# A change to a kernel

A Trainium2 kernel in Tile. Each change is traced through the code before it is run; then its result is given, and at the end why.

## The inputs

From the reference program:

~~~python
D_MODEL = 1024
BATCH = 1
SEQ = 1024
DEPTH = 2
GRID_W = 64
CTX_LEN = 256
HEAD_DIM = 64
Q_BLOCK = 128
WINDOW = 128
ROPE_THETA = 10000.0
EPS = 1e-6
NEG_INF = -1e30
A_Q_HEADS = 8
A_KV_HEADS = 2
A_GROUP = A_Q_HEADS // A_KV_HEADS
B_HEADS = 8
B_Q_RANK = 256
B_KV_RANK = 128
B_NOPE = 64
B_ROPE = 32
B_V = 64
C_Q_HEADS = 8
C_KV_HEADS = 2
C_GROUP = C_Q_HEADS // C_KV_HEADS
D_HEADS = 4
D_V = 2 * HEAD_DIM
EVEN_SIZES = (A_Q_HEADS * HEAD_DIM, A_KV_HEADS * HEAD_DIM, A_KV_HEADS * HEAD_DIM, B_Q_RANK, B_KV_RANK, B_ROPE)
ODD_SIZES = (C_Q_HEADS * HEAD_DIM, C_KV_HEADS * HEAD_DIM, C_KV_HEADS * HEAD_DIM,
             D_HEADS * 2 * HEAD_DIM, D_HEADS * 2 * HEAD_DIM, D_HEADS * D_V)
EVEN_IN = sum(EVEN_SIZES)
ODD_IN = sum(ODD_SIZES)
MIX_WIDTH = A_Q_HEADS * HEAD_DIM + B_HEADS * B_V
FFN_HIDDEN = -(-8 * D_MODEL // (3 * 256)) * 256
N_EVEN = (DEPTH + 1) // 2
N_ODD = DEPTH // 2
kernel_name = "hybrid_diffusion_prefix_trunk"
_drawn_inputs = setup_inputs
def setup_inputs(seed: int = 0) -> dict:
    key = jax.random.key(seed)
    ks = jax.random.split(key, 24)
    D = D_MODEL
    def nrm(k, shape, scale):
        return jax.random.normal(k, shape, jnp.float32) * scale
    return {
        "x": nrm(ks[0], (BATCH, SEQ, D), 1.0),
        "c": nrm(ks[1], (BATCH, D), 1.0),
        "ctx": nrm(ks[2], (BATCH, CTX_LEN, D), 1.0),
        "c_ctx": nrm(ks[3], (D,), 1.0),
        "ada_w": nrm(ks[4], (DEPTH, D, 6 * D), 0.5 * D ** -0.5),
        "ada_b": nrm(ks[5], (DEPTH, 6 * D), 0.02),
        "norm_g": 1.0 + nrm(ks[6], (DEPTH, 4, D), 0.1),
        "ffn_w_in": nrm(ks[7], (DEPTH, D, 2 * FFN_HIDDEN), D ** -0.5),
        "ffn_w_out": nrm(ks[8], (DEPTH, FFN_HIDDEN, D), FFN_HIDDEN ** -0.5),
        "ev_w_in": nrm(ks[9], (N_EVEN, D, EVEN_IN), D ** -0.5),
        "ev_sink": nrm(ks[10], (N_EVEN, A_Q_HEADS), 0.5),
        "ev_q_norm": 1.0 + nrm(ks[11], (N_EVEN, B_Q_RANK), 0.1),
        "ev_w_uq": nrm(ks[12], (N_EVEN, B_Q_RANK, B_HEADS * (B_NOPE + B_ROPE)), B_Q_RANK ** -0.5),
        "ev_kv_norm": 1.0 + nrm(ks[13], (N_EVEN, B_KV_RANK), 0.1),
        "ev_w_ukv": nrm(ks[14], (N_EVEN, B_KV_RANK, B_HEADS * (B_NOPE + B_V)), B_KV_RANK ** -0.5),
        "ev_w_out": nrm(ks[15], (N_EVEN, MIX_WIDTH, D), MIX_WIDTH ** -0.5),
        "od_w_in": nrm(ks[16], (N_ODD, D, ODD_IN), D ** -0.5),
        "od_qk_norm": 1.0 + nrm(ks[17], (N_ODD, 2, HEAD_DIM), 0.1),
        "od_lambda": nrm(ks[18], (N_ODD, 4, HEAD_DIM), 0.1),
        "od_subln": 1.0 + nrm(ks[19], (N_ODD, D_V), 0.1),
        "od_w_out": nrm(ks[20], (N_ODD, MIX_WIDTH, D), MIX_WIDTH ** -0.5),
    }
def setup_inputs(seed=0):
    import zlib
    import numpy as np
    out = dict(_drawn_inputs(seed))
    spreads = {}
    factors = {'ev_sink': 8.0, 'ev_q_norm': 6.746, 'od_qk_norm': 8.0, 'od_subln': 4.178}
    for name, (base, spread) in spreads.items():
        noise = np.random.default_rng([zlib.crc32(name.encode()), seed]).standard_normal(out[name].shape)
        drawn = base * np.exp(spread * noise) if base else spread * noise
        out[name] = __import__('jax').numpy.asarray(drawn.astype(out[name].dtype))
    for name, factor in factors.items():
        out[name] = (out[name] * factor).astype(out[name].dtype)
    return out
~~~

## The kernel

This version passes the check below. Parts that the changes do not touch are left out, as marked.

~~~python
import math
from collections import deque
from contextlib import ExitStack
import numpy as np
import concourse.bass as bass
import concourse.tile as tile
from concourse import mybir
F32 = mybir.dt.float32
F32R = mybir.dt.float32r
I32 = mybir.dt.int32
AF = mybir.ActivationFunctionType
ALU = mybir.AluOpType
AX = mybir.AxisListType
P = 128
D = 1024
KT = D // P
SEQ = 1024
CTX = 256
TOK = SEQ + CTX
HID = 2816
NJ = HID // P
EPS = 1e-6
NEG = -1e30
GRID_W = 64
LAM_INIT = 0.8 - 0.6 * math.exp(-0.3)
# ... lines 26 to 32 stand in the diff
class FM:
    def __init__(self, pr, n, dt):
        self.n = n
        self.per = 1024 // n
        self.tiles = [pr.T(dt) for _ in range(KT // self.per)]
    def __getitem__(self, kt):
        o = (kt % self.per) * self.n
        return self.tiles[kt // self.per][:, o:o + self.n]
class Prog:
    def __init__(self, ctx, nc, tc, d, out):
        self.nc, self.tc, self.d, self.out = nc, tc, d, out
        self.cp = ctx.enter_context(tc.tile_pool(name="cp", bufs=1))
        self.sp = ctx.enter_context(tc.tile_pool(name="sp", bufs=24))
        self.tp = ctx.enter_context(tc.tile_pool(name="tp", bufs=44))
        self.up = ctx.enter_context(tc.tile_pool(name="up", bufs=13))
        self.pb = ctx.enter_context(tc.tile_pool(name="pb", bufs=8, space=bass.MemoryType.PSUM))
        self.dp = ctx.enter_context(tc.tile_pool(name="dp", bufs=1, space=bass.MemoryType.DRAM))
        self.count = 0
        self.bg = []
        self.seq = deque()
        self.slow = deque()
        self.late = deque()
        self.stored = {}
    def nm(self, s):
        self.count += 1
        return f"{s}{self.count}"
    def T(self, dt=F32):
        return self.tp.tile([P, 1024], dt, tag="T", name=self.nm("T"))
    def U(self, dt=F32):
        return self.up.tile([P, 512], dt, tag="U", name=self.nm("U"))
    def S(self):
        return self.sp.tile([P, 16], F32, tag="S", name=self.nm("S"))
    def b(self):
        return self.pb.tile([P, 512], F32, tag="b", name=self.nm("b"))
    def dram(self, shape, dt=F32R):
        return self.dp.tile(shape, dt, name=self.nm("scr"))
    def load(self, dst, src):
# ... lines 70 to 82 stand in the diff
    def drain(self):
        while self.bg or self.seq:
            self.tick()
    def drain_slow(self):
        while self.slow:
            self.run(self.slow.popleft())
    def defer(self, f, after):
        self.late.append([after, f])
    def age(self):
        for e in self.late:
            e[0] -= 1
        while self.late and self.late[0][0] <= 0:
            self.late.popleft()[1]()
    def flush(self):
        while self.late:
            self.late.popleft()[1]()
    @staticmethod
    def run(gen):
        for _ in gen:
            pass
    def tt(self, o, a, b, op, eng=None):
        (eng or self.nc.vector).tensor_tensor(out=o, in0=a, in1=b, op=op)
    def sub(self, o, a, b):
        self.tt(o, a, b, ALU.subtract)
    def mul(self, o, a, b):
        self.tt(o, a, b, ALU.mult)
    def add(self, o, a, b):
        self.tt(o, a, b, ALU.add)
    def ts(self, o, a, s1, s2=None, op0=ALU.mult, op1=ALU.add, eng=None):
        if s2 is None:
            (eng or self.nc.vector).tensor_scalar(out=o, in0=a, scalar1=s1, scalar2=None, op0=op0)
        else:
# ... lines 115 to 122 left out
    def mm3(self, ps, terms):
        n = len(terms)
        for i, (wh, wl, xh, xl) in enumerate(terms):
# ... lines 126 to 136 left out
    def setup(self):
# ... lines 138 to 140 left out
        self.ident = self.cp.tile([P, P], F32, name="ident")
        self.load(self.ident, d["ident"])
# ... lines 143 to 149 left out
        self.silc = self.cp.tile([P, KT, 32], F32, name="silc")
# ... lines 151 to 155 left out
    def g_ada(self, l, g, ahead=2):
        nc, d = self.nc, self.d
        ws = {}
        def load(kt):
            ws[kt] = [self.T(), self.T()]
            for i in range(2):
                c0 = g * 2048 + i * 1024
                self.load(ws[kt][i], d["ada_w"][l, kt * P:(kt + 1) * P, c0:c0 + 1024])
        for kt in range(ahead):
            load(kt)
            if ahead < KT:
                yield
        yield
        ps = self.b()
        for kt in range(KT):
            if kt + ahead < KT:
                load(kt + ahead)
            for q in range(4):
                self.mm(ps[32 * q:32 * q + 32, :], self.silc[:, kt, :],
                        ws[kt][q // 2][:, (q % 2) * 512:(q % 2) * 512 + 512], kt == 0, kt == KT - 1)
            del ws[kt]
            yield
        sb = self.U()
        nc.scalar.copy(sb, ps)
        yield
        ps = self.b()
        for b in range(4):
            nc.tensor.transpose(ps[:, b * P:(b + 1) * P], sb[:, b * P:(b + 1) * P], self.ident)
        mv = self.mod[l][:, g * 16:(g + 1) * 16, :].rearrange("p (q b) v -> p b q v", q=4)
        pv = ps.rearrange("p (b q r) -> p b q r", b=4, q=4)[:, :, :, 0:2]
        c0 = C_AB + l * 48 + g * 16
        bv = self.par[:, c0:c0 + 16].rearrange("p (q b) -> p b q", q=4).unsqueeze(3).to_broadcast([P, 4, 4, 2])
        for b in range(4):
            self.add(mv[:, b], pv[:, b], bv[:, b])
        self.derive(l, g)
    def derive(self, l, g):
        def gain(i):
            c0 = C_NG + (l * 4 + i) * 8
            return self.par[:, c0:c0 + 8].unsqueeze(2).to_broadcast([P, 8, 2])
        m, dr = self.mod[l], self.der[l]
        if g == 0:
            self.stt(dr[:, 0], m[:, 8:16, :], 1.0, gain(0), ALU.add, ALU.mult)
        if g == 1:
            self.mul(dr[:, 1], m[:, 16:24, :], gain(1))
        if g == 2:
            self.stt(dr[:, 2], m[:, 32:40, :], 1.0, gain(2), ALU.add, ALU.mult)
            self.mul(dr[:, 3], m[:, 40:48, :], gain(3))
    def rstd(self, acc, n, dim, g=1):
        nc = self.nc
        nt = n // P
        w = nt * g
        ones = self.ones[:, 0:1] if g == 1 else self.ones[:, 1:3]
        ps = self.b()
        for t in range(nt):
            self.mm(ps[:, t * g:(t + 1) * g], acc[:, t * P:(t + 1) * P], ones, True, True)
        v, y, a = self.S(), self.S(), self.S()
        v, y, a = v[:, :w], y[:, :w], a[:, :w]
        gp = nc.gpsimd
        self.ts(v, ps[:, :w], 1.0 / dim, EPS)
        self.ts(y.bitcast(I32), v.bitcast(I32), -0.5, 1597463007.0)
        for _ in range(3):
            self.tt(a, y, y, ALU.mult, eng=gp)
            self.tt(a, a, v, ALU.mult, eng=gp)
# ... lines 219 to 234 stand in the diff
        if first:
            self.nc.scalar.activation(acc[:, :n], x, AF.Square)
        else:
            t = self.U()
            self.nc.scalar.activation(t[:, :n], x, AF.Square)
            self.tt(acc[:, :n], acc[:, :n], t[:, :n], ALU.add, eng=self.nc.gpsimd)
    def sumsq(self, x, n, kts=KT):
        acc = self.U()
        for kt in range(kts):
            self.sq_add(acc, x[kt], n, kt == 0)
        return acc
    def g_modnorm(self, x, n, A, Bv, put, acc=None):
        nc = self.nc
        if acc is None:
            acc = self.sumsq(x, n)
            yield
        cols = self.rstd(acc, n, D)
        yield
        rb = self.bcast(cols)
        hi, lo = FM(self, n, F32R), FM(self, n, F32R)
        for kt in range(KT):
            t = self.U()[:, :n]
            self.stt(t, x[kt], A(kt), rb[:, :n])
            nc.scalar.activation(hi[kt], t, AF.Identity, bias=Bv(kt))
            self.stt(lo[kt], t, Bv(kt), f32(hi[kt]), ALU.add, ALU.subtract)
            if kt % 2:
                yield
        put((hi, lo))
    def g_residual(self, y, acc, src, G, acc2):
        n = y.n
        cols = self.rstd(acc, n, D)
        xs = []
# ... lines 267 to 272 left out
        yield
        rb = self.bcast(cols)
        for i in range(len(y.tiles)):
            if i + 1 < len(y.tiles):
                fetch(i + 1)
            for j in range(y.per):
                kt = i * y.per + j
                self.stt(y[kt], y[kt], G(kt), rb[:, :n])
                self.add(y[kt], y[kt], xs[i][:, j * n:(j + 1) * n])
                if acc2 is not None:
                    self.sq_add(acc2, y[kt], n, kt == 0)
                if kt % 2:
                    yield
# ... lines 286 to 291 left out
    def load_fm(self, src, c):
        n = CHUNKS[c][1]
        x = FM(self, n, F32)
        for i, t in enumerate(x.tiles):
# ... lines 296 to 299 left out
    def store_fm(self, dst, x):
        n = x.n
        for i, t in enumerate(x.tiles):
# ... lines 303 to 305 left out
    def rope(self, q, cos, sin, half, rows=P, n=512):
        mask = [(i + half) % (2 * half) + (i // (2 * half)) * 2 * half for i in range(32)]
        s = self.U()
# ... lines 309 to 316 left out
    def split_out(self, q, dst, c, r0):
        t0, n = CHUNKS[c]
        rows = q.shape[0]
# ... lines 320 to 322 left out
    def proj(self, wsrc, order, h, evac, ahead=3):
        return Proj(self, wsrc, order, h, evac, ahead)
    def run_jobs(self, jobs):
        jobs = list(jobs)
        pv = deque()
        jobs[0].load()
        exps = []
        def turn(score, work):
            mx = score() if score else None
            todo = [pv.popleft() for _ in range(min(work, len(pv)))]
# ... lines 333 to 336 left out
            for i, (pre, main) in enumerate(todo):
                if i:
                    pre()
                main()
# ... lines 341 to 344 left out
        due = deque()
        for k, job in enumerate(jobs[:-1]):
            due.append((starts[k + 1] + jobs[k + 1].npieces() - 1 + job.delay(), job))
        slot = 0
        for idx, job in enumerate(jobs):
            if idx + 1 < len(jobs):
                jobs[idx + 1].load()
            for pieces, ex in job.s_steps():
                n = len(pieces)
                for i, piece in enumerate(pieces):
                    for e in exps[len(exps) * i // n:len(exps) * (i + 1) // n]:
                        e()
                    if due and due[0][0] <= slot:
                        pv.extend(due.popleft()[1].pv_steps())
                    left = max((due[0][0] if due else starts[-1]) - slot, 1)
                    turn(piece, min(2, (len(pv) + left // 2) // left))
                    slot += 1
                    self.tick()
                exps = ex
        owner = jobs[-1]
        for _, j in due:
            pv.extend(j.pv_steps())
        for e in exps:
            e()
        pv.extend(owner.pv_steps())
        while pv:
            turn(None, 1)
            self.tick()
        self.flush()
class Proj:
    def __init__(self, pr, wsrc, order, h, evac, ahead):
        self.pr, self.wsrc, self.order, self.h, self.evac, self.ahead = pr, wsrc, order, h, evac, ahead
        self.first = list(dict.fromkeys(i for i, _ in order))
        self.raws, self.conv = {}, {}
        self.started = False
    def fetch(self, k):
        if k < len(self.first):
            i = self.first[k]
            self.raws[i] = self.pr.T()
            self.pr.load(self.raws[i][:, :self.wsrc[i].shape[1]], self.wsrc[i])
    def cv(self, k):
        if k < len(self.first):
            i = self.first[k]
            if i not in self.conv:
                self.conv[i] = self.pr.wsplit(self.raws.pop(i), self.wsrc[i].shape[1])
    def load(self):
        self.started = True
        for k in range(self.ahead):
            self.fetch(k)
    def start(self):
        if not self.started:
            self.load()
        self.cv(0)
    def run(self, mid=None):
        pr, order = self.pr, self.order
        self.start()
        last = {i: k for k, (i, _) in enumerate(order)}
        seen = 0
        for k, (i, c) in enumerate(order):
            pr.until(lambda: c in self.h)
            if mid and k == mid[0]:
                mid[1]()
            if i in self.first[seen:seen + 1]:
                seen += 1
                self.fetch(seen + self.ahead - 1)
            if k + 1 < len(order) and order[k + 1][0] in self.first[seen:seen + 1]:
                self.cv(seen)
            wh, wl = self.conv[i]
            m = self.wsrc[i].shape[1] // KT
            n = CHUNKS[c][1]
            hi, lo = self.h[c]
            ps = pr.b()
            pr.mm3(ps[:m, :n], [(wh[:, q * m:(q + 1) * m], wl[:, q * m:(q + 1) * m], hi[q], lo[q])
                                for q in range(KT)])
# ... lines 419 to 425 stand in the diff
        self.passes, self.vt, self.loadf, self.epi = passes, vt, loadf, epi
        self.sinks, self.local, self.neglam, self.rout = sinks, local, neglam, rout
    def load(self):
        if self.loadf:
            self.loadf()
    def npieces(self):
        return 2 if self.local is not None else 3 if self.full else 1
    def nslots(self):
        return self.nq * self.npieces() * (1 if self.neglam is None else 2)
    def delay(self):
        return 0 if self.neglam is None else DLAG * 3
    def s_steps(self):
        pr = self.pr
        self.pb = []
        self.pc = pr.T() if self.local is None else None
        self.z = pr.S()
        self.r = pr.S()
        self.neg = pr.S()
        self.mx = pr.S()
        for h, q0, q1 in self.sinks:
            c = C_SINK + h
            pr.nc.gpsimd.tensor_copy(self.mx[:, 4 * q0 + 2:4 * q1:4],
                                     pr.par[:, c:c + 1].to_broadcast([P, q1 - q0]))
        if self.local is not None:
            return [self.s_local(qi) for qi in range(self.nq)]
        return [self.scores(si, qi) for qi in range(self.nq) for si in range(1 if self.neglam is None else 2)]
    def mms(self, si, qi, kind, a, b):
        pr = self.pr
        s = pr.b()[:, :b - a]
        passes = self.passes(si, qi)
        for pi, (lq, rk) in enumerate(passes):
            pr.mm(s, lq, rk(kind, a, b), pi == 0, pi == len(passes) - 1)
        return s
    def scores(self, si, qi):
        pr, nc = self.pr, self.pr.nc
# ... lines 461 to 480 left out
        def ex(i):
            kind, a, b = parts[i]
            if i == 0:
                if self.neglam is not None:
# ... lines 485 to 493 left out
                else:
                    own["x"], own["c"] = pr.T(), pr.U()[:, :256]
# ... lines 496 to 504 left out
        pr, nc = self.pr, self.pr.nc
# ... lines 506 to 513 left out
        pr.tt(pb, pb, pb1, ALU.add, eng=nc.gpsimd)
        pr.stt(pc, pc1, s[:, 11:12], pc, ALU.mult, ALU.add)
    def sums(self):
        pr, nc = self.pr, self.pr.nc
        nq, r = self.nq, self.r
        if self.neglam is None:
            w = 3 if self.full else 1 if self.local is None else 2
# ... lines 521 to 531 left out
    def recip(self):
        src = self.r[:, 4:4 + self.nq]
        dst = self.rout if self.rout is not None else self.r[:, :self.nq]
        if len(dst.shape) == 3:
            src = src.rearrange("p (a b) -> p a b", a=dst.shape[1])
        self.pr.nc.vector.reciprocal(out=dst, in_=src)
    def s_local(self, qi):
        pr, nc = self.pr, self.pr.nc
        i = self.local + qi
# ... lines 541 to 545 left out
        def local():
# ... lines 547 to 550 left out
                out=pb[:, 256:256 + w], in0=s, in1=pr.mask[:, mc:mc + w], scale=1.0, scalar=-3.0e38,
                op0=ALU.add, op1=ALU.max, accum_out=m[:, 0:1])
        def context():
            s = st["c"] = self.mms(0, qi, "c", 0, 256)
            def mx():
                nc.vector.tensor_reduce(out=m[:, 1:2], in_=s, axis=AX.X, op=ALU.max)
                nc.vector.tensor_reduce(out=neg, in_=m, axis=AX.X, op=ALU.max, negate=True)
            return mx
        def ex(k):
            pb = self.pb[qi]
            src, dst = (pb[:, 256:256 + w],) * 2 if k == 0 else (st.pop("c"), pb[:, 0:256])
            nc.scalar.activation(dst, src, AF.Exp, bias=neg, accum_out=z[:, k:k + 1])
        return [local, context], [lambda: ex(0), lambda: ex(1)]
    def pcol(self, qi, kt):
        if self.local is None:
            if kt >= 8:
                o = qi * 256 + (kt - 8) * P
                return self.pc[:, o:o + P]
            return self.pb[qi][:, kt * P:(kt + 1) * P]
        lo = max(self.local + qi - 1, 0)
        o = (kt - 8) * P if kt >= 8 else 256 + (kt - lo) * P
        return self.pb[qi][:, o:o + P]
    def keys(self):
        if self.local is not None:
            ks = []
            for kt in range(8):
                qs = [q for q in range(self.nq) if abs(self.local + q - kt) <= 1]
                if qs:
                    ks.append((kt, qs[0], qs[-1] + 1))
            return ks + [(8, 0, self.nq), (9, 0, self.nq)]
        return [(kt, 0, self.nq) for kt in (range(10) if self.full else (8, 9))]
    def pv_steps(self):
# ... lines 583 to 588 stand in the diff
            pt = pr.b()
            for q in range(q0, q1):
                nc.tensor.transpose(pt[:, q * P:(q + 1) * P], self.pcol(q, kt), pr.ident)
            a, b = q0 * P, q1 * P
            hi, lo = pr.U(F32R), pr.U(F32R)
            nc.scalar.copy(hi[:, a:b], pt[:, a:b])
            st[j] = (hi[:, a:b], lo[:, a:b], pt[:, a:b])
        def low(j):
            hi, lo, pt = st[j]
            pr.sub(lo, pt, f32(hi))
            st[j] = (hi, lo)
        def pv(j):
            kt, q0, q1 = ks[j]
            hi, lo = st.pop(j)
            if j == 0:
                st["o"] = pr.b()
            vs = self.vt(kt)
            for v, which, a, b in vs:
                a, b = max(a, q0), min(b, q1)
                o, s = st["o"][:, a * P:b * P], slice((a - q0) * P, (b - q0) * P)
                ps = (hi,) if which == "h" else (hi, lo)
                for p in ps:
                    pr.mm(o, v, p[:, s], not st["begun"], j == n - 1 and p is ps[-1])
                    st["begun"] = True
        def pre(j):
            if 1 <= j <= n:
                low(j - 1)
        def main(j):
            if j < n:
# ... lines 618 to 630 stand in the diff
    tabA = [pr.T(), pr.T()]
    tabB = [pr.T(), pr.T()]
    pr.tab = {"A": tabA, "B": tabB}
    VA = [pr.T(F32R) for _ in range(5)]
    va = lambda kt: VA[kt // 2][:, (kt % 2) * 512:(kt % 2) * 512 + 384]
    cq, cqn, ckvn = {}, {}, {}
    def rope(q, c, which, half, rows=P):
        if c != "c":
            n = CHUNKS[c][1]
            cs, sn = pr.tabs(which, c, rows)
            pr.rope(q, cs, sn, half, rows, n)
    def norm_split(x, kts, n, dim, col, put):
        acc = pr.sumsq(x, n, kts)
        yield
        cols = pr.rstd(acc, n, dim)
        yield
        rb = pr.bcast(cols)
        out = []
        w = kts * n
        if 2 * w <= 1024:
            t = pr.T(F32R)
            his, los = t[:, :w], t[:, w:2 * w]
        else:
            his, los = pr.T(F32R), pr.T(F32R)
        for kt in range(kts):
            hi, lo = his[:, kt * n:(kt + 1) * n], los[:, kt * n:(kt + 1) * n]
            g = pr.par[:, col + kt:col + kt + 1]
            pr.stt(x[kt], x[kt], g, rb[:, :n])
            pr.split(x[kt], hi, lo)
            out.append((hi, lo))
        put(out)
    def evac(i, c, ps):
        t0, n = CHUNKS[c]
        if i < 4:
            q = pr.U()[:, :n]
# ... lines 666 to 668 left out
        elif i == 4:
            q = pr.U()[:, :n]
# ... lines 671 to 673 left out
        elif i == 5:
            v = pr.U()[:, :n]
            nc.scalar.copy(v, ps)
            pt = pr.b()
            for t in range(n // P):
                nc.tensor.transpose(pt[:, t * P:(t + 1) * P], v[:, t * P:(t + 1) * P], pr.ident)
# ... lines 680 to 692 left out
        elif i == 8:
            x = pr.U()[:, :n]
            nc.scalar.copy(x, ps)
            pr.bg.append(norm_split([x], 1, n, 128, C_KVN, lambda o: ckvn.__setitem__(c, o)))
        else:
            q = pr.U()[:32, :n]
# ... lines 699 to 701 left out
    ws = [d["ev_in"][i] for i in range(9)] + [d["ev_kpe"]]
    lead = (6, 7, 8, 9, 4)
    order = [(i, c) for c in "cab" for i in lead] + [(i, c) for i in (0, 1, 2, 3, 5) for c in "cab"]
    pj = pr.proj(ws, order, h, evac)
# ... lines 706 to 708 left out
    yield
    pj.run()
# ... lines 711 to 720 left out
    for i in range(10):
        for c in "cab":
            t0, n = CHUNKS[c]
            ps = pr.b()[:, :n]
            q = pr.U()[:, :n]
# ... lines 726 to 759 left out
    pr.tab = None
    mask = pr.U()
    pr.load(mask[:, :384], d["mask"])
    pr.mask = mask
    jobs = []
    K, Q = {}, {}
    def load_a(hd):
# ... lines 767 to 769 left out
        q = Q["A", hd] = (pr.T(F32R), pr.U(F32R))
        src = QA[hd * 64:hd * 64 + 64].rearrange("r x n -> x r n")
        pr.load(f32(q[0]), f32(src[:, :, 0:SEQ]))
        pr.load(f32(q[1][:, :CTX]), f32(src[:, :, SEQ:TOK]))
    def load_b(hd):
        t = [pr.T(F32R) for _ in range(5)]
        for j, nope, pe, p0 in ((0, QN, QP, hd * 32), (2, KN, KP, 0)):
            for r0, src in ((0, nope[hd * 64:hd * 64 + 64]), (64, pe[p0:p0 + 32])):
                r = slice(r0, r0 + src.shape[0])
# ... lines 779 to 811 left out
        jobs.append(Job(pr, 4, False, lambda si, qi, ps=ps, h0=h0: ps(h0 + qi // 2, "c", 0, qi % 2), vc, loadf,
                        pair.epi("c"), [(h0, 0, 2), (h0 + 1, 2, 4)] if A else [], rout=pair.rout("c")))
# ... lines 814 to 818 left out
    jobs[-1].loadf = lambda: pr.seq.append(pre_out())
    pr.run_jobs(jobs)
    pr.mask = None
    pr.drain()
class Pair:
    def __init__(self, pr, OT, row):
        self.pr, self.OT, self.row = pr, OT, row
        self.st = {}
    def state(self, c):
        if c not in self.st:
            self.st[c] = {"r": self.pr.S(), "n": 0}
        return self.st[c]
    def rout(self, c, e=None):
        r = self.state(c)["r"]
        nt = CHUNKS[c][1] // P
        if e is None:
            return r[:, 0:2 * nt].rearrange("p (t e) -> p e t", e=2)
        return r[:, e:2 * nt:2]
    def epi(self, c, e=None):
        pr, nc = self.pr, self.pr.nc
        t0, n = CHUNKS[c]
        def f(job, o):
            st = self.state(c)
            if "t" not in st:
                st["t"] = pr.T()
            t = st["t"]
            main, mv = t[:, :n], t[:, 512:512 + n]
            for h in (0, 1) if e is None else (e,):
                src = o[:, h * n:(h + 1) * n] if e is None else o[:, :n]
                a, b = (0, 64) if h == 0 else (64, 0)
                x = pr.U()
                nc.scalar.copy(main[a:a + 64], src[a:a + 64])
                nc.scalar.copy(x[b:b + 64, :n], src[b:b + 64])
                pr.spill(mv[a:a + 64], x[b:b + 64, :n])
                st["n"] += 1
            if st["n"] == 2:
                pr.defer(lambda: self.fin(c), 3)
        return f
    def fin(self, c):
        pr, nc = self.pr, self.pr.nc
        t0, n = CHUNKS[c]
# ... lines 860 to 873 stand in the diff
def store_out(pr, OT, row, c, x):
    pr.stored[c] = pr.stored.get(c, 0) + 1
    pr.split_out(x, OT, c, row * P)
def odd_mixer(pr, h, OT, pre_out):
    nc, d = pr.nc, pr.d
    QC, KC, QD, KD = (pr.dram([rows, 2, t]) for rows, t in ((512, SEQ), (P, TOK), (512, SEQ), (512, TOK)))
    tabA = [pr.T(), pr.T()]
    pr.tab = {"A": tabA}
    w, s = pr.U(), pr.S()
    pr.load(w[:, 256:512], d["lam"])
    lp = w[:, 256:512].rearrange("p (a b x) -> p a b x", a=2, b=2)
    neglam = pr.cp.tile([P, 1], F32, name="neglam")
    subg = pr.cp.tile([P, 1], F32, name="subg")
    for a in range(2):
        pr.mul(w[:, 64 * a:64 * a + 64], lp[:, a, 0], lp[:, a, 1])
        nc.vector.tensor_reduce(out=s[:, a:a + 1], in_=w[:, 64 * a:64 * a + 64], axis=AX.X, op=ALU.add)
    nc.scalar.activation(s[:, 2:4], s[:, 0:2], AF.Exp)
    pr.sub(neglam, s[:, 3:4], s[:, 2:3])
    pr.ts(neglam, neglam, -LAM_INIT, None, ALU.add)
    pr.ts(subg, pr.par[:, C_SUB:C_SUB + 1], 1.0 - LAM_INIT)
    def rope(q, c):
        if c != "c":
            cs, sn = pr.tabs("A", c)
            pr.rope(q, cs, sn, 16, P, CHUNKS[c][1])
    def qknorm(q, c, col, scale, out):
        n = CHUNKS[c][1]
        sq = pr.U()
# ... lines 901 to 908 stand in the diff
            pr.ts(q, q, scale)
        rope(q, c)
        out()
    def evac(i, c, ps):
        t0, n = CHUNKS[c]
        q = pr.U()[:, :n]
        if i < 4:
            nc.scalar.copy(q, ps)
            pr.bg.append(qknorm(q, c, 0, 0.125, lambda: pr.split_out(q, QC, c, i * P)))
        elif i == 4:
            nc.scalar.copy(q, ps)
            pr.bg.append(qknorm(q, c, 1, 1.0, lambda: pr.split_out(q, KC, c, 0)))
        elif i < 9:
            nc.scalar.activation(q, ps, AF.Copy, scale=0.125)
            rope(q, c)
            pr.split_out(q, QD, c, (i - 5) * P)
        else:
            nc.scalar.copy(q, ps)
            rope(q, c)
            pr.split_out(q, KD, c, (i - 9) * P)
    ws = [d["od_qk"][i] for i in range(13)]
    qorder = lambda i: "ab" if i in (0, 1, 2, 3, 5, 6, 7, 8) else "cab"
    lead = (4, 9, 10, 11)
    order = [(i, c) for i in lead for c in "ca"] + [(i, "b") for i in lead] + \
        [(i, c) for i in (12, 0, 1, 2, 3, 5, 6, 7, 8) for c in qorder(i)]
    pj = pr.proj(ws, order, h, evac)
    pj.load()
    yield
    pj.start()
    for tl, nm in zip(tabA, ("cosA", "sinA")):
        pr.load(tl, d[nm])
    pj.run()
    pr.drain()
    pr.tab = None
    wv = []
    for hf in range(2):
# ... lines 945 to 950 left out
        wv.append([tuple(t[:, (k % 3) * 320:(k % 3) * 320 + 320] for t in parts[k // 3]) for k in range(KT)])
# ... lines 952 to 954 left out
    for c in "cab":
        t0, n = CHUNKS[c]
        hi, lo = h[c]
        for t in range(n // P):
# ... lines 959 to 963 left out
            for hf in range(2):
                ps = pr.b()[:, :320]
                for k in range(KT):
# ... lines 967 to 969 left out
                    pr.mm(ps, lo[k][:, s], wh, False, k == KT - 1)
# ... lines 971 to 978 left out
            pr.tick()
# ... lines 980 to 1006 left out
    for hd in range(4):
        for c, i0 in (("a", 0), ("b", 4)):
# ... lines 1009 to 1013 left out
            def epi(job, o, hd=hd, c=c):
                t, sq = pr.U(), pr.U()
                nc.scalar.copy(t, o)
                def s1():
                    rb = pr.bcast(job.r[:, :4])
                    pr.mul(t, t, rb)
                    nc.scalar.activation(sq, t, AF.Square)
                    pr.defer(s2, 2)
                def s2():
                    cols = pr.rstd(sq, 512, P)
                    pr.defer(lambda: s3(cols), 3)
                def s3(cols):
                    rb = pr.bcast(cols)
                    pr.stt(t, t, subg, rb)
                    store_out(pr, OT, 4 + hd, c, t)
                pr.defer(s1, 1)
            jobs.append(Job(pr, 4, True, passes, vt, (lambda hd=hd: load_d(hd)) if c == "a" else None, epi,
                            neglam=neglam))
    jobs[-1].loadf = lambda: pr.seq.append(pre_out())
    pr.run_jobs(jobs)
    pr.drain()
def load_dup(pr, src, r0):
    kt = [pr.T(F32R) for _ in range(3)]
    r = src[r0:r0 + 64]
    for o in (0, 64):
        for x in range(2):
            pr.load(f32(kt[x][o:o + 64]), f32(r[:, x, 0:SEQ]))
        pr.load(f32(kt[2][o:o + 64, 0:512].rearrange("p (x n) -> p x n", x=2)), f32(r[:, :, SEQ:TOK]))
    return kt
def stack_passes(q, kt, i):
    lq = q[:, i * P:(i + 1) * P]
    return [(lq, lambda k, a, b, x=x: kt[2][:, x * 256 + a:x * 256 + b] if k == "c" else kt[x][:, a:b])
            for x in range(2)]
class OutFFN:
    def __init__(self, pr, l, chunks, OT, xsrc, put_x, next_norm, slow=None):
        self.pr, self.l, self.chunks, self.OT = pr, l, chunks, OT
        self.xsrc, self.put_x, self.next_norm, self.slow = xsrc, put_x, next_norm, slow
        self.X1 = pr.dram([D, TOK], F32)
        self.h2, self.y, self.acc, self.oh = {}, {}, {}, {}
# ... lines 1053 to 1059 stand in the diff
        return t[:, t0:t0 + n]
    def load_o(self, c):
        pr = self.pr
        assert pr.stored[c] == KT
        pr.stored[c] = 0
        t0, n = CHUNKS[c]
        per = 512 // n
        tiles = []
        for i in range(KT // per):
            t = pr.T(F32R)
            src = self.OT[i * per * P:(i + 1) * per * P, :, t0:t0 + n]
            for k in range(per):
                tiles.append(t[:, k * 2 * n:(k + 1) * 2 * n].rearrange("p (x n) -> p x n", x=2))
                pr.load(f32(tiles[-1]), f32(src[k * P:(k + 1) * P]))
        self.oh[c] = tuple([t[:, x] for t in tiles] for x in range(2))
    def g_pre(self):
        pr = self.pr
        self.p1.start()
        for c in self.chunks:
            while pr.stored.get(c) != KT:
                yield
            self.load_o(c)
            yield
    def after(self, c):
        pr, l = self.pr, self.l
        n = CHUNKS[c][1]
        y = self.y.pop(c)
        acc2 = pr.U()
        yield from pr.g_residual(y, self.acc.pop(c), self.xsrc(c), pr.vec(pr.der[l], 1, c), acc2)
        pr.store_fm(self.view(self.X1, c), y)
        yield from pr.g_modnorm(y, n, pr.vec(pr.der[l], 2, c), pr.mvec(l, 3, c),
                                lambda o: self.h2.__setitem__(c, o), acc2)
    def evac(self, i, c, ps):
        pr = self.pr
        n = CHUNKS[c][1]
        if i == 0:
            self.y[c], self.acc[c] = FM(pr, n, F32), pr.U()
        pr.nc.scalar.copy(self.y[c][i], ps)
        pr.sq_add(self.acc[c], self.y[c][i], n, i == 0)
        if i == KT - 1:
            self.oh.pop(c)
            pr.seq.append(self.after(c))
    def fetch(self, kind, j):
        d, l = self.pr.d, self.l
        if j < NJ:
            src = d["ffn_out"][l, j * P:(j + 1) * P, :] if kind == "o" else d["ffn_in"][l, j + NJ * (kind == "u")]
            self.raws[kind, j] = self.pr.wload(src)
    def cv(self, kind, j):
        if j < NJ and (kind, j) in self.raws:
            self.conv[kind, j] = self.pr.wsplit(self.raws.pop((kind, j)))
    def begin(self):
        for k in "gu":
            self.fetch(k, 0)
        for k in "gu":
            self.cv(k, 0)
        for k in "ogu":
            self.fetch(k, k != "o")
    def gu(self, j, c):
        pr = self.pr
        n = CHUNKS[c][1]
        hi, lo = self.h2[c]
        ps = {}
        for kind in "gu":
            wh, wl = self.conv[kind, j]
            ps[kind] = pr.b()[:, :n]
            pr.mm3(ps[kind], [(wh[:, k * P:(k + 1) * P], wl[:, k * P:(k + 1) * P], hi[k], lo[k])
                              for k in range(KT)])
            pr.tick()
        sg = pr.U()[:, :n]
        pr.nc.scalar.activation(sg, ps["g"], AF.Silu)
        pr.mul(sg, sg, ps["u"])
        ah, al = pr.U(F32R)[:, :n], pr.U(F32R)[:, :n]
        pr.split(sg, ah, al)
        self.act[j, c] = (ah, al)
    def down(self, j, c):
        pr = self.pr
        n = CHUNKS[c][1]
        if j == 0:
            self.yacc[c] = FM(pr, n, F32)
        if j == NJ - 1:
            self.acc[c] = pr.U()
        ah, al = self.act.pop((j, c))
        wh, wl = self.conv["o", j]
        y = self.yacc[c]
        for f in range(KT):
            ps = pr.b()[:, :n]
            s = slice(f * P, (f + 1) * P)
            pr.mm3(ps, [(wh[:, s], wl[:, s], ah, al)])
            if j == 0:
                pr.nc.scalar.copy(y[f], ps)
            else:
                pr.add(y[f], y[f], ps)
            if j == NJ - 1:
                pr.sq_add(self.acc[c], y[f], n, f == 0)
        pr.tick()
    def finish(self, c):
        pr = self.pr
        n = CHUNKS[c][1]
        y = self.yacc.pop(c)
        acc2 = pr.U() if self.next_norm else None
        yield from pr.g_residual(y, self.acc.pop(c), self.view(self.X1, c), pr.vec(pr.der[self.l], 3, c), acc2)
        self.put_x(c, y)
        if self.next_norm:
            yield from self.next_norm(c, y, acc2)
# ... lines 1164 to 1170 stand in the diff
        order = [(j, c) for j in (0, 1) for c in first] + [(j, rest) for j in (0, 1)]
        order += [(j, c) for j in range(2, NJ - 2) for c in self.chunks]
        order += [(j, c) for c in self.chunks for j in (NJ - 2, NJ - 1)]
        started = -1
        for k, (j, c) in enumerate(order):
            pr.until(lambda: c in self.h2)
            if (j, c) == (NJ - 2, self.chunks[0]):
                pr.drain_slow()
            if (j, c) == (NJ - 1, rest) and hook:
                hook()
            if j > started:
                started = j
                self.cv("o", j)
                if j:
                    for kind in "gu":
                        self.fetch(kind, j + 1)
                self.fetch("o", j + 1)
            if k + 1 < len(order) and order[k + 1][0] > started:
                for kind in "gu":
                    self.cv(kind, order[k + 1][0])
            self.gu(j, c)
            if j > 0:
                self.down(j - 1, c)
            if j == NJ - 1:
                self.down(j, c)
                self.h2.pop(c)
                pr.seq.append(self.finish(c))
def program(ctx, nc, tc, d, out):
    pr = Prog(ctx, nc, tc, d, out)
    pr.setup()
    src0 = {"a": d["xT"][:, 0:512], "b": d["xT"][:, 512:1024], "c": d["ctxT"]}
    h0, h1 = {}, {}
# ... lines 1203 to 1217 left out
    f0 = OutFFN(pr, 0, "cab", OT0, lambda c: src0[c], put2, norm1, slow=(1, 0))
# ... lines 1219 to 1222 left out
    ada = pr.g_ada(0, 0, KT)
    next(ada)
    xs["a"] = pr.load_fm(src0["a"], "a")
    next(m0)
    xs["b"] = pr.load_fm(src0["b"], "b")
    accs = {c: pr.sumsq(xs[c], CHUNKS[c][1]) for c in "ca"}
    pr.run(ada)
    for c in "cab":
        pr.seq.append(norm0(c, xs[c], accs.get(c)))
    pr.slow.append(pr.g_ada(0, 1))
    pr.slow.append(pr.g_ada(0, 2))
    pr.run(m0)
    f0.run(lambda: next(m1))
    pr.slow.append(pr.g_ada(1, 1))
    pr.slow.append(pr.g_ada(1, 2))
    pr.run(m1)
    f1.run()
# ... lines 1240 to 1251 left out
def constants():
# ... lines 1253 to 1258 left out
    return {"cosA": cA, "sinA": sA, "cosB": cB, "sinB": sB, "mask": mask, "ident": np.eye(P, dtype=np.float32)}
def columns(w):
    n = w.shape[1] // P
    return np.ascontiguousarray(w.reshape(KT, P, n, P).transpose(2, 1, 0, 3)).reshape(n, P, KT * P)
def layout(i):
# ... lines 1264 to 1283 left out
    o["ev_kpe"] = np.ascontiguousarray(ev[:, 1152:].reshape(KT, P, 32).transpose(1, 0, 2)).reshape(P, KT * 32)
# ... lines 1285 to 1295 left out
    o["od_v"] = np.stack([np.ascontiguousarray(v.reshape(KT, P, 320).transpose(1, 0, 2)).reshape(P, KT * 320)
                          for v in halves])
    return o
def kernel(**inputs):
# ... lines 1300 to 1303 left out
    for name, a in layout(inputs).items():
        a = np.ascontiguousarray(a)
        arrays[f"in_{name}_dram"] = a
        d[name] = nc.dram_tensor(f"in_{name}_dram", a.shape, mybir.dt.from_np(a.dtype), kind="ExternalInput").ap()
# ... lines 1308 to 1313 left out
~~~

## The check

Each version is built for the chip and then run in the instruction-level simulator with its race detector on. The run must end, and the outputs must be finite and agree with the reference within bounds. A version can fail by a data race, a semaphore race, a deadlock, NaN or inf, wrong values, a read of memory that it has not written, or a refusal by the build. The simulator fills memory that was never written with NaN and refuses most reads of bytes that still belong to an earlier tile. Tile gives a tile its slot at its first write; tiles of one tag take their slots in the order in which the code first writes them, while other ready work may be reordered; a deadlock over slots is found when the kernel is built.

## Change 1, to the kernel above

~~~diff
--- before.py
+++ after.py
@@ -26,7 +26,9 @@
 C_NG, C_AB, C_QN, C_KVN, C_QK, C_SUB, C_SINK, C_CC = 0, 64, 160, 162, 163, 165, 166, 174
 NPAR = 190
 LAG = 2
+ALAG = 3
 DLAG = 1
+PACE = 2
 CHUNKS = {"a": (0, 512), "b": (512, 512), "c": (1024, 256)}
 def f32(ap):
     return ap.bitcast(F32)
@@ -70,13 +72,15 @@
         self.nc.sync.dma_start(dst, src)
     def spill(self, dst, src):
         self.nc.gpsimd.dma_start(dst, src)
-    def tick(self):
+    def tick(self, pace=1):
         for g in list(self.bg):
             if next(g, self) is self:
                 self.bg.remove(g)
-        for q in (self.seq, self.slow):
-            if q and next(q[0], self) is self:
-                q.popleft()
+        for _ in range(pace):
+            if self.seq and next(self.seq[0], self) is self:
+                self.seq.popleft()
+        if self.slow and next(self.slow[0], self) is self:
+            self.slow.popleft()
     def until(self, ready):
         while not ready():
             self.tick()
@@ -219,16 +223,17 @@
             self.ts(a, a, -0.5, 1.5, eng=gp)
             self.tt(y, y, a, ALU.mult, eng=gp)
         return y
+    def expand(self, cols):
+        w = cols.shape[1]
+        e = self.U()[:, :w * 64]
+        self.nc.gpsimd.tensor_copy(e.rearrange("p (t x) -> p t x", x=64), cols.unsqueeze(2).to_broadcast([P, w, 64]))
+        return e
     def bcast(self, cols, g=1):
         nc = self.nc
         rb = self.b()
-        nt = cols.shape[1] // g
-        if g == 2:
-            e = self.U()
-            nc.vector.tensor_copy(e[:, :nt * P].rearrange("p (t x) -> p t x", x=64),
-                                  cols.unsqueeze(2).to_broadcast([P, 2 * nt, 64]))
+        nt = cols.shape[1] if g == 1 else cols.shape[1] // P
         for t in range(nt):
-            src = cols[:, t:t + 1].to_broadcast([P, P]) if g == 1 else e[:, t * P:(t + 1) * P]
+            src = cols[:, t:t + 1].to_broadcast([P, P]) if g == 1 else cols[:, t * P:(t + 1) * P]
             nc.tensor.transpose(rb[:, t * P:(t + 1) * P], src, self.ident)
         return rb
     def sq_add(self, acc, x, n, first):
@@ -419,7 +424,7 @@
             self.evac(i, c, ps[:m, :n])
             if last[i] == k:
                 del self.conv[i]
-            pr.tick()
+            pr.tick(PACE if n == 512 else 1)
 class Job:
     def __init__(self, pr, nq, full, passes, vt, loadf, epi, sinks=(), local=None, neglam=None, rout=None):
         self.pr, self.nq, self.full = pr, nq, full
@@ -583,6 +588,7 @@
         pr, nc = self.pr, self.pr.nc
         ks = self.keys()
         n = len(ks)
+        lag = LAG if self.local is None else ALAG
         st = {"begun": False}
         def tr(j):
             kt, q0, q1 = ks[j]
@@ -618,13 +624,13 @@
                 tr(j)
             if j == 1:
                 self.sums()
-            if j == min(4, n + LAG - 2):
+            if j == min(4, n + lag - 2):
                 self.recip()
-            if j >= LAG:
-                pv(j - LAG)
-            if j == n + LAG - 1:
+            if j >= lag:
+                pv(j - lag)
+            if j == n + lag - 1:
                 self.epi(self, st.pop("o"))
-        return [(lambda j=j: pre(j), lambda j=j: main(j)) for j in range(n + LAG)]
+        return [(lambda j=j: pre(j), lambda j=j: main(j)) for j in range(n + lag)]
 def even_mixer(pr, h, OT, pre_out):
     nc, d = pr.nc, pr.d
     QA, KA, QN, QP, KN, KP = (pr.dram([rows, 2, TOK]) for rows in (512, P, 512, 256, 512, 32))
@@ -860,14 +866,10 @@
         st = self.st.pop(c)
         t, r = st["t"], st["r"]
         main, mv = t[:, :n], t[:, 512:512 + n]
-        e = pr.U()
-        nc.gpsimd.tensor_copy(e[:, :n].rearrange("p (t x) -> p t x", x=64),
-                              r[:, :2 * n // P].unsqueeze(2).to_broadcast([P, 2 * n // P, 64]))
+        e = pr.expand(r[:, :2 * n // P])
         pr.tt(main, main, mv, ALU.add, eng=nc.gpsimd)
         def last():
-            rb = pr.b()
-            for k in range(n // P):
-                nc.tensor.transpose(rb[:, k * P:(k + 1) * P], e[:, k * P:(k + 1) * P], pr.ident)
+            rb = pr.bcast(e, 2)
             pr.mul(main, main, rb[:, :n])
             store_out(pr, self.OT, self.row, c, main)
         pr.defer(last, 3)
@@ -901,8 +903,10 @@
         nc.scalar.activation(sq[:, :n], q, AF.Square)
         yield
         cols = pr.rstd(sq, n, 64, 2)
+        e = pr.expand(cols)
         yield
-        rb = pr.bcast(cols, 2)
+        yield
+        rb = pr.bcast(e, 2)
         g = pr.par[:, C_QK + col:C_QK + col + 1]
         pr.stt(q, q, g, rb[:, :n])
         if scale != 1.0:
@@ -1053,7 +1057,9 @@
         self.raws, self.conv, self.act, self.yacc = {}, {}, {}, {}
         self.first, self.rest = chunks[:-1], chunks[-1]
         ws = [pr.d["w_out"][l, i] for i in range(KT)]
-        self.p1 = pr.proj(ws, [(i, c) for i in range(KT) for c in self.first], self.oh, self.evac)
+        skew = 3 if len(chunks) > 2 else 0
+        order = [(i + (skew if k == 0 else 0), c) for i in range(-skew, KT) for k, c in enumerate(self.first)]
+        self.p1 = pr.proj(ws, [(i, c) for i, c in order if 0 <= i < KT], self.oh, self.evac)
         self.p2 = pr.proj(ws, [(i, self.rest) for i in range(KT)], self.oh, self.evac)
     def view(self, t, c):
         t0, n = CHUNKS[c]
@@ -1164,7 +1170,7 @@
     def run(self, hook=None):
         pr, first, rest = self.pr, self.first, self.rest
         pr.drain_slow()
-        self.p1.run((len(first) * (KT - 1), self.p2.start))
+        self.p1.run((len(first) * KT - 2, self.p2.start))
         self.p2.run((KT - 3, self.begin))
         if self.slow:
             pr.slow.append(pr.g_ada(*self.slow))
~~~

### Trace

1. The hunks, in diff order.
 - Constants `ALAG = 3` and `PACE = 2`.
 - `tick(pace)`: `bg` and `slow` advance once, `seq` up to `pace` times.
 - `expand` (new, one "U" tile written by GpSimd); `bcast(g=2)` now takes the expanded tile; one PSUM "b" tile as before.
 - `Proj.run` calls `pr.tick(PACE if n == 512 else 1)`.
 - `pv_steps`: `lag` is 3 for local jobs; touches the "U" pairs hi/lo and the index of `pv`.
 - `Pair.fin` uses `expand` and `bcast(e, 2)`.
 - `qknorm`: expand before the yield, one more yield.
 - `OutFFN`: p1 order is skewed by 3 for three chunks; touches "T" tiles of `conv`.
 - `run`: the index at which `p2.start` fires.

2. `tick`. With `pace=2` the test `if self.seq and next(self.seq[0], self) is self` runs twice; after a `popleft` the second trip rechecks `self.seq`, so an empty deque is safe. A generator appended by a finishing one is reached in order. Values that depend on the step count use `until`, which loops until the key exists. Nothing here drops a step.

3. `expand` shapes. In `qknorm`, n=512 gives `rstd(..., 2)` nt=4, w=8, so `e` is [P, 512], viewed as [P, 8, 64]; `cols.unsqueeze(2).to_broadcast([P, 8, 64])` matches. n=256 gives w=4 and 256 columns. `bcast(e, 2)` takes `cols.shape[1] // P` = 4 or 2 transposes of [P, 128], filling exactly the `rb[:, :n]` that is read. In `fin`, `r[:, :2 * n // P]` is 8 or 4 wide: same sizes. For g=1, `nt = cols.shape[1]`, as earlier. No column of `rb` is read unwritten.

4. Engine legality of `expand`. `rstd` returns `y`, an "S" tile in SBUF, whose last Newton steps run on GpSimd; `e` is SBUF. The Trainium skill's PSUM page bars GpSimd from PSUM, and neither operand is there. Its GPSIMD page warns that consecutive Pool instructions are no barrier between cores; this copy stays on its own partitions, and Tile tracks the dependency between `y` and `e` anyway.

5. Can the longer `qknorm` exhaust 13 "U" slots? Longest run: i=0..3 over "ab", eight in a row, each `tick` moving every `bg` entry once. A generator now ends on its fourth tick, so four coexist. When the oldest ends: newest holds q; next q, sq; third q, e; oldest q, e, plus the `rope` tile. That is 8, with one more for a `g_ada` `sb`; the body of `split_out` is left out. Even two for `split_out` give 11. It fits.

6. Skewed order, chunks "cab", `first` = "ca". Generated and filtered: (0,c),(1,c),(2,c),(3,c),(0,a),(4,c),(1,a),(5,c),(2,a),(6,c),(3,a),(7,c),(4,a),(5,a),(6,a),(7,a): 16 entries, each pair once. Within a chunk i ascends, so `evac` creates `y[c]` at i=0 and pops `oh` at i=7, after all of that chunk's matmuls.

7. Is `conv[i]` there when used? k=0: seen=1, fetch(3), next i=1, cv(1). k=1: fetch(4), cv(2). k=2: fetch(5), cv(3). k=3: seen=4, fetch(6), next is i=0, no cv. k=4 (0,a): next is 4 = `first[4]`, cv(4); then `last[0]` is 4 and conv 0 goes. k=5: seen=5, fetch(7). k=6 cv(5), k=8 cv(6), k=10 cv(7) precede (5,c), (6,c), (7,c). At k=15 `first[8:9]` is empty. Every lookup finds its entry.

8. "T" slots, 44. At cv(4) or cv(5): four convs (8), three raws, two new: 13. `oh`: c has 4 tiles, a and b 8 each, 20 in all. `y`: c 2, a 4. Sum 39. The mixer's tiles are finished, since `pr.run(m0)` has ended, and `drain_slow` has emptied the `g_ada` loads. After (7,c), `oh["c"]` frees 4, while `after(c)` adds about 2 fetched tiles and 4 of hi/lo, with convs at 8 and no raws: 16+6+6+8 = 36. At k=14 `p2.start` adds 3 raws and 2 convs against convs of 4: 16+6+6+9 = 37. All below 44.

9. The hook index. Three chunks: 2*8-2 = 14, equal to the former 2*7. For a two-chunk "ab" FFN it moves from 7 to 6, with skew 0 and `range(0, 8)`; `oh` is then only 16, so five p2 tiles one trip earlier cost nothing critical.

10. `ALAG` indices. Local jobs have 5 window keys plus 2, n=7. j runs 0..9; `tr` for 0..6, `low(j-1)` for 1..7, `pv(j-3)` for 3..9, recip at min(4, 8) = 4, epi at 9. `pv(0)` at j=3 follows `low(0)` at j=1, so the popped entry is (hi, lo). `stop` stays on key n-1. The accumulation is unchanged.

11. Does the lag overrun "U"? `tr(j)` runs before `pv(j-3)`, so at j=3..6 parts of four pairs are live: at most 8 tiles, against at most 6. Beside them: `mask` 1; `Q["A", hd]` one each, two for a pair and at most a third when the next head is loaded ahead; and `e` of a deferred `fin`. That is at most 8+1+3+1 = 13, just the limit in the worst overlap. The epi tile `x` belongs to j=9 of the earlier job, before the new pairs exist. Job assembly is left out, so this sum is an upper estimate from printed lines, and it does not exceed 13.

12. Does the extra pv step create a backlog? Ten steps in eight slots: len/left 10/8, 9/7, 8/6, 7/5 give 1 each; 6/4 gives 2, 4/3 gives 1, 3/2 gives 2, 1/1 gives 1. All ten go before the next due. In a seven-slot window: 1,2,1,2,1,2,1, also ten. `pb` is last read in `tr(6)`, so its lifetime is not stretched. PSUM: `pt` ends at `low`, and `o` still spans n steps; no bank is held longer.

13. Weighing. No race is introduced, since all ordering is Tile's, and no arithmetic changes. The riskiest new claim is the fourth hi/lo pair in the 13-slot "U" pool, closed by the sum of at most 13; next is the "T" peak of 39 under 44. The forecast is a pass, the remaining doubt lying in slot counts over lines left out.

Verdict before the run: it passes the check (chance of passing: 77 in 100).

### Result

The version deadlocked.

~~~text
DeadlockException: Deadlock detected!
Tile T215_943 (needed by I-944, InstTensorCopy from kernel.py::123) is waiting for a slot of tag 'T' of pool 'tp' (bufs=44); all of that tag's slots are held by T100_363, T101_364, T111_426, T112_427, T117_466, T118_467, T119_468, T120_469, T121_470, T122_471, T123_472, T124_473, T129_490, T130_492, T131_493, T143_561, T144_563, T145_564, T150_601, T157_640, T162_676, T167_719, T185_812, T186_813, T187_814, T188_815, T189_816, T190_817, T191_818, T192_819, T197_836, T198_837, T210_907, T211_908, T34_147, T35_148, T36_149, T37_150, T46_162, T47_163, T78_296, T79_297, T80_298, T81_299.
If the tiles on a line above must be live at the same time, raise bufs= for their tag or give some of them another tag.
  line 1315, in kernel: with tile.TileContext(nc) as tc, ExitStack() as ctx:
~~~

## Trying a fix

I-944, likely the TensorCopy in `split_out` of even job (9, "a"), needs T215 while all 44 "T" slots are held: tables T34-T37; five lead conversions, 10; three raws, T129, T143, T157; `h` of all chunks, 20; likely one normalised tile each from jobs 7 and 8 on "c", T150 and T162; likely `cq` T167; two `g_ada` pairs, T197/T198 and T210/T211. `PACE` ran two norm steps per tick, so all eight tiles T185-T192 of `h["b"]` were written by job (8, "a"). With one step, two would be, beside three of `xs["b"]`: 41. The `g_ada` matmuls that free slots come two ticks later, likely behind the blocked vector work. `seq` must not double while `slow` holds weights. Testing `pr.slow` covers the odd projection too and keeps the pace in `OutFFN`.

~~~diff
--- before.py
+++ after.py
@@ -425,5 +425,5 @@
             if last[i] == k:
                 del self.conv[i]
-            pr.tick(PACE if n == 512 else 1)
+            pr.tick(PACE if n == 512 and not pr.slow else 1)
 class Job:
     def __init__(self, pr, nq, full, passes, vt, loadf, epi, sinks=(), local=None, neglam=None, rout=None):
~~~

While `g_ada` is queued, `seq` again takes one step per tick, as in the passing kernel, so the count at T215 falls from 44 to 41. The output projections start after `drain_slow` and keep two steps; the traced "T" peak there is 39. The remaining risk is a fault that the first one hid: four hi/lo pairs in the 13 "U" slots of local attention, the longer `qknorm`, or the skewed order. These were never reached, which keeps the chance moderate. Chance of passing: 74 in 100.

The patched version passed the check.

The run confirms that one `seq` step per tick while `slow` is queued removes the deadlock; the patched version was not run on a chip. The patch cures the fault for the check. It gives up the doubled pace in any projection while `slow` is nonempty. A pace held by each `Proj` and set to 1 in `even_mixer` would be another place. The identity of T150, T162, T167 and I-944 rests in part on left-out lines, and the count of 41 is reasoned from the code; no message shows it.

## Why change 1 failed

The rule that decides is a slot at first write, in code order: a tile in a full pool waits until a holder's last reader is ordered, and later tiles of its tag wait behind it. It comes from the check's statement and the message. Before the change, one `seq` step to each `slow` step protected these lines: by the count above, T215 came in the code when only two of the eight output tiles of chunk b's norm had been written, beside three input tiles still to be read again. Each step trades at most one input tile for two output tiles, so a norm that is further along holds more slots.

On a chip. The build stops while the instructions are being ordered, so no program exists and nothing reaches a chip.

The trace in hindsight. Step 2 is true but stopped short. It asked of `for _ in range(pace):` only whether a step is dropped, not which tiles a quicker `seq` makes live together. Step 8 summed `T` for `OutFFN` alone, and `Proj.run` also serves `even_mixer`, whose projection no step visited. Step 13's "`T` peak of 39 under 44" is thus false for the kernel, whatever it is for the FFN.

The printed code gave the warning. `order = [(i, c) for c in "cab" for i in lead]` keeps each lead weight pair until chunk b, and `self.slow` stands unpaced beside the paced `self.seq` in `tick`. Running those two queues tick by tick through that order, with `g_ada`'s `ahead=2` loads counted, would have shown the pool filling up; the last few slots belong to tiles that are partly written in left-out lines.

To carry over. When a change alters how fast one background queue advances relative to another, recount the shared pool at every caller of that tick, including tiles whose last reader is a later chunk, and not only at the phase the change seems aimed at.
